# A change to a kernel

A Trainium2 kernel in raw Bass. Each change is traced through the code before it is run; then its result is given, and at the end why.

## The inputs

From the reference program:

~~~python
D_MODEL = 1024
BATCH = 1
SEQ = 256
DEPTH = 2
N_META = 16
HEAD_DIM = 64
N_Q_HEADS = 8
N_KV_HEADS = 2
GROUP = N_Q_HEADS // N_KV_HEADS
ATTN_WIDTH = N_Q_HEADS * HEAD_DIM
KV_WIDTH = N_KV_HEADS * HEAD_DIM
WINDOW = 128
BLOCK = 128
CONV_CH = D_MODEL // 2
CONV_WIDTH = 31
N_BUCKETS = 32
MAX_DISTANCE = 128
D_FF = 2816
N_EXPERTS = 8
TOP_K = 2
D_EXPERT = 1408
N_DENSE = (DEPTH + 1) // 2
N_MOE = DEPTH // 2
ALPHA = (2 * DEPTH) ** 0.25
BETA = (8 * DEPTH) ** -0.25
LN_EPS = 1e-5
Q_END = ATTN_WIDTH
K_END = Q_END + KV_WIDTH
V_END = K_END + KV_WIDTH
GLU_END = V_END + 2 * CONV_CH
GA_END = GLU_END + D_MODEL
GC_END = GA_END + D_MODEL
IN_WIDTH = GC_END
GRID_W = 64
CTX_LEN = 256
N_MIXERS = 2
N_HEADS = 16
HEAD_DIM_2 = D_MODEL // N_HEADS
NA_KH = 8
NA_KW = 16
NA_QCB = NA_KW
NA_KCB = 2 * NA_KW
WA_KV_HEADS = 4
WA_GROUPS = N_HEADS // WA_KV_HEADS
WA_WINDOW = 128
WA_BLOCK = 128
FFN_RES = 0.5
ROPE_BASE = 10000.0
N_MOD = 9
ALPHA_2 = (2 * DEPTH) ** 0.25
NEG_INF = -1e30
def setup_inputs(seed=0):
    out = dict(first_inputs(seed))
    for name, value in second_inputs(seed + 1).items():
        if name != "x":
            out[name + "_2"] = value
    return out
def setup_inputs(seed=0):
    import zlib
    import numpy as np
    out = dict(_drawn_inputs(seed))
    spreads = {}
    factors = {'conv_b': 4.659,
     'conv_ln_g': 14.112,
     'conv_ln_b': 26.286,
     'sinks': 23.664,
     'ctx_2': 121.39,
     'b_mod_2': 7.934,
     'na_rpb_2': 64.0,
     'wa_sinks_2': 143.894,
     'rel_bias': 2.817,
     'c_ctx_2': 3.21}
    for name, (base, spread) in spreads.items():
        noise = np.random.default_rng([zlib.crc32(name.encode()), seed]).standard_normal(out[name].shape)
        drawn = base * np.exp(spread * noise) if base else spread * noise
        out[name] = __import__('jax').numpy.asarray(drawn.astype(out[name].dtype))
    for name, factor in factors.items():
        out[name] = (out[name] * factor).astype(out[name].dtype)
    return out
~~~

## The kernel

This version passes the check below. Parts that the changes do not touch are left out, as marked.

~~~python
import math
from contextlib import ExitStack, nullcontext
import numpy as np
import concourse.bass as bass
import concourse.mybir as mybir
F32 = mybir.dt.float32
F32R = mybir.dt.float32r
U32 = mybir.dt.uint32
ACT = mybir.ActivationFunctionType
ALU = mybir.AluOpType
AX_X = mybir.AxisListType.X
P = 128
D = 1024
KC = D // P
NMETA, SEQ, CTX = 16, 256, 256
# ... lines 16 to 23 left out
D_EXP = 1408
KH = D_EXP // P
DOWN_CUT = 6
N_EXP = 8
CONVC = 512
KCV = CONVC // P
TAPS = 31
# ... lines 31 to 35 left out
PIECES = 2
PIECE_SLOTS = 4
PIECE_W = 1024
AHEAD = 2
BANK_SETS = 4
LAT, CTXT, BOTH = (NMETA, SEQ), (L1, CTX), (NMETA, T2)
FIRST_UPS = 8
W_STEP = 2048
WIN_TILES = [3, 4, 5, 6, 0, 1, 2] + list(range(7, 15))
CONV_FROM, CONV_TAPS = 4, 3
MOD_STEPS = 2 * 9 * D // 256
MOD_PER_EXPERT = MOD_STEPS // N_EXP
# ... lines 48 to 58 left out
V_DW = V_CB + 8
V_BM = V_DW + 2 * KCV * TAPS
V_END = V_BM + 144
# ... lines 62 to 95 left out
class Phase:
    def __init__(self, name, prev, n_iter, kinds, cols, last, steps=None):
        self.steps = steps
        self.name, self.n_iter, self.kinds, self.cols, self.n, self.last = name, n_iter, kinds, cols, len(kinds), last
# ... lines 100 to 110 left out
    def piece(self, i, s, h):
        return self.p0 + PIECES * s + h + i * self.pieces
    def piece_slot(self, s, h):
        return (PIECES * s + h) % PIECE_SLOTS
    def evacs(self, kind, i, s):
        if kind == "d":
            return self.d0 + self.kinds[:s].count("d") + i * self.kinds.count("d")
        return self.a0 + s - self.kinds[:s].count("d") + i * (self.n - self.kinds.count("d"))
# ... lines 119 to 139 left out
        before = self.prev if isinstance(i, int) and i == 0 else self
        follow = before.pieces - 1 - max(x for x in range(before.pieces) if x % PIECE_SLOTS == q)
        return self.piece(i, 0, 0) - follow
    def bank_user(self, i, s):
        if s >= BANK_SETS:
            kind = self.kinds[s - BANK_SETS]
            return kind, self.evacs(kind, i, s - BANK_SETS + 1)
        kind = self.kinds[-1]
        after = self.n - 1 - max(x for x in range(self.n) if x % BANK_SETS == s)
        assert set(self.kinds[self.n - BANK_SETS:]) == {kind}
        return kind, self.evacs(kind, i, 0) - after
def expert_steps(first_ups, sweeps):
    lat_ctx = [LAT, CTXT]
    steps = [("u", 0, k, r) for r in lat_ctx for k in range(first_ups)]
# ... lines 154 to 160 left out
def plan():
    ph = {}
    prev = None
    full, down = [W_STEP] * KH, [D_EXP] * KC
    def add(name, n_iter, kinds, cols=None, steps=None):
        nonlocal prev
# ... lines 167 to 176 stand in the diff
        add(f"wout{i}", 1, "dddd")
# ... lines 178 to 184 stand in the diff
    add_steps("wo0", "d", linear_steps(list(range(4)) * 2, [LAT] * 4 + [CTXT] * 4))
    add_steps("fb0", "d", expert_steps(FIRST_UPS, True))
    add_steps("fa1", "d", expert_steps(FIRST_UPS, True))
    add_steps("waqkv", "a", linear_steps(list(range(6)) + [4, 5], [LAT] * 6 + [CTXT] * 2))
    add("wo1", 1, "dddd")
    add("fb1", 2, "d" * 19, full + down)
    return ph
class HalfNorm:
# ... lines 193 to 196 left out
        self.c0 = (LAT, CTXT)[half][0]
# ... lines 198 to 203 left out
    def base(self, c=0):
# ... lines 205 to 213 left out
def half_norms(ph):
    long = dict(var=3, rstd=3, make={4: (0, 3, 0, 1), 5: (3, 5, 1, 3), 6: (5, 7, 3, 5), 7: (7, 8, 5, 8)})
    up = dict(var=2, rstd=2, make={3: (0, 2, 0, 1), 4: (2, 4, 1, 3), 5: (4, 6, 3, 5), 6: (6, 8, 5, 8)})
    short = dict(var=2, rstd=2, make={2: (0, 2, 0, 1), 3: (2, 8, 1, 8)})
    six = dict(var=2, rstd=2, make={3: (0, 3, 0, 2), 4: (3, 6, 2, 5), 5: (6, 8, 5, 8)})
    last = {n: ph[n].n - KC for n in ("fa0", "fb0", "fa1")}
# ... lines 220 to 223 left out
class Tally:
    def __init__(self, sem):
        self.sem, self.n, self.off = sem, 0, 0
    def inc(self, ins, by=1):
        self.n += by
        ins.then_inc(self.sem, by)
        return ins
    @property
    def value(self):
        return self.n + self.off
def build(nc, ins, out):
    ph = plan()
# ... lines 236 to 242 left out
    with ctx:
        def sb(name, shape, dt=F32, where=None):
            return (where or ctx).enter_context(nc.sbuf_tensor(name, shape, dt))
        def sem(name):
            return ctx.enter_context(nc.semaphore(name))
        RAW = sb("RAW", [P, RAW_SLOTS, W_STEP])
        WH = [sb(f"WH{h}", [P, PIECE_W], F32R) for h in range(PIECE_SLOTS)]
        WL = [sb(f"WL{h}", [P, PIECE_W], F32R) for h in range(PIECE_SLOTS)]
        H = sb("H", [P, KC, TALL])
# ... lines 252 to 258 stand in the diff
        VEC = sb("VEC", [P, V_END])
        MOD = sb("MOD", [P, 2, MOD_STEPS, 2])
        RT = sb("RT", [P, KC, N_EXP])
        CC = sb("CC", [P, KC, 2])
        SCF = sb("SCF", [P, KC, 2])
# ... lines 264 to 276 left out
        MX8 = sb("MX8", [P, 2, 8])
        IX8 = sb("IX8", [P, 2, 8], U32)
        IXF = sb("IXF", [P, 2, 8])
# ... lines 280 to 285 stand in the diff
            HIDH = sb("HIDH", [P, KH, T2], F32R, region)
# ... lines 287 to 294 stand in the diff
            QKV = sb("QKV", [P, 24, T2], where=region)
            NB = sb("NB", [P, 2, 2, SEQ], where=region)
            QS2 = sb("QS2", [P, 2, T2], where=region)
            SB2 = sb("SB2", [P, 4, T2], where=region)
            PT2 = sb("PT2", [P, 2, T2], where=region)
            OS2 = sb("OS2", [P, 4, P], where=region)
        with ExitStack() as region:
# ... lines 302 to 312 left out
            with ExitStack() as sub:
                Q1 = sb("Q1", [P, 6, L1], where=sub)
                B1 = [sb(f"B1_{q}", [P, 8, n], where=sub) for q, n in enumerate((NMETA, NMETA + P, L1))]
            with ExitStack() as sub:
                MIXH = sb("MIXH", [P, KC, L1], F32R, sub)
                MIXL = sb("MIXL", [P, KC, L1], F32R, sub)
        PS = [ctx.enter_context(nc.psum_tensor(f"PS{b}", [P, 512], F32)) for b in range(8)]
# ... lines 320 to 326 stand in the diff
        s_vec = sem("s_vec")
        s_btab = sem("s_btab")
        s_x = sem("s_x")
        s_raw = [sem(f"s_raw{r}") for r in range(RAW_SLOTS)]
        s_hi = sem("s_hi")
        s_lo = sem("s_lo")
# ... lines 333 to 338 stand in the diff
        s_ms = sem("s_ms")
        s_uh = sem("s_uh")
        s_ul = sem("s_ul")
# ... lines 342 to 353 left out
        s_dve = sem("s_dve")
# ... lines 355 to 385 left out
        s_silc = sem("s_silc")
# ... lines 387 to 412 left out
        LN_BASE, base = {}, 0
# ... lines 414 to 420 left out
        SIL_BASE, base = {}, 0
# ... lines 422 to 424 left out
        HID_BASE, base = {}, 0
# ... lines 426 to 485 left out
        def multiplied(eng, p, i, s):
            eng.wait_ge(s_pc, p.piece(i, s, PIECES - 1) + 1)
# ... lines 488 to 492 left out
        def freed(a, it, u, ring):
            base = a.unit0 + it * a.units
# ... lines 495 to 501 left out
        def reach(eng, sm, value):
            if not (isinstance(value, int) and value <= 0):
                eng.wait_ge(sm, value)
        def vec(col, n=1):
            return VEC[:, col:col + n]
        def mod(layer, idx, c, s):
            t = layer * 72 + idx * KC + c
# ... lines 509 to 515 stand in the diff
        def up_number(p, s):
            return sum(t == "u" for t, _, _, _ in p.steps[:s])
        def hid_made(p, s):
            _, e, _, r = p.steps[s]
            return [max(up_number(p, x) for x, (t, e2, k2, r2) in enumerate(p.steps)
                        if t == "u" and e2 == e and k2 == k and r2[0] < r[0] + r[1] and r[0] < r2[0] + r2[1]) + 1 for k in range(KH)]
# ... lines 522 to 524 left out
        def _(sp):
            def load(p, i, s, src):
                if not (p.prev is None and s < RAW_SLOTS):
                    sp.wait_ge(s_lo, p.raw_user(i, s))
                sp.dma_start(RAW[:, s % RAW_SLOTS, 0:p.cols[s]], src).then_inc(s_raw[s % RAW_SLOTS], 16)
            def straight(name, w, k0=0):
# ... lines 531 to 546 stand in the diff
                iterate(sp, p, body)
            def bias_tiles(layer):
                if layer == 0:
                    sp.wait_ge(s_browd, 32)
                sp.wait_ge(s_pc, ph[f"win{layer}"].p0)
# ... lines 552 to 558 left out
            for i in range(DEPTH):
                if i == 0:
                    sp.dma_start(H[:, :, 0:L1], ins["tokens"]).then_inc(s_x, 16)
                for s, t in enumerate(WIN_TILES):
                    load(ph[f"win{i}"], 0, s, ins["w_in"][i][t])
                bias_tiles(i)
                if i == 0:
                    sp.dma_start(H[:, :, L1:TALL], ins["ctx"]).then_inc(s_x, 16)
                straight(f"proj{i}", ins["w_proj"][i])
                straight(f"wout{i}", ins["w_out"][i])
# ... lines 569 to 575 stand in the diff
                    load(p, 0, s, ins["w_gu" if t == "u" else "w_dn"][e0 + e, k])
            for i in range(DEPTH):
                in_steps(f"fa{i}", 2 + N_EXP + 4 * i)
                w, p = (ins["w_wa"], ph["waqkv"]) if i else (ins["w_na"], ph["naqkv"])
                for s, (_, _, k, _) in enumerate(p.steps):
                    load(p, 0, s, w[k])
# ... lines 582 to 586 left out
                if i == 0:
                    a = atts["na"]
                    sp.wait_ge(s_nas, 16 * 64)
                    sp.wait_ge(s_pc, ph["naqkv"].p0)
# ... lines 591 to 600 left out
                else:
                    experts("fb1", 2 + N_EXP + 6)
            sp.wait_ge(s_ln, LN_BASE["2b1"] + KC)
            sp.dma_start(out, H[:, :, NMETA:L1]).then_inc(s_out, 16)
            sp.wait_ge(s_out, 16)
        @block.gpsimd
        def _(pool):
# ... lines 608 to 613 stand in the diff
                for qr in range(4):
                    for h in range(16):
                        src = bass.AP(tensor=rpb_rows.tensor,
# ... lines 617 to 620 left out
            def bias_row_copies(layer):
                if layer == 0:
# ... lines 623 to 625 left out
                    pool.dma_start(bias_rows, bias_row.to_broadcast([8, P, 2 * BW])).then_inc(s_browd, 16)
# ... lines 627 to 631 left out
            def conv(layer, c0, n):
                pool.wait_ge(s_evd, ph[f"win{layer}"].evacs("d", 0, 4))
# ... lines 634 to 636 left out
                def product(w):
                    pool.tensor_scalar(PT1[:, w % 2, 0:n], HPAD[:, c, c0 + w:c0 + w + n],
                                       vec(V_DW + (layer * KCV + c) * TAPS + w), None, ALU.mult).then_inc(s_pcv, 1)
                pool.tensor_scalar(y, HPAD[:, c, c0:c0 + n], vec(V_DW + (layer * KCV + c) * TAPS),
                                   vec(V_CB + 4 * layer + c), ALU.mult, ALU.add).then_inc(s_pcv, 1)
                product(1)
                for w in range(1, TAPS):
                    pool.wait_ge(s_pcv, steps0 + 2 * w)
                    pool.tensor_tensor(y, y, PT1[:, w % 2, 0:n], ALU.add).then_inc(s_pcv, 1)
                    if w + 1 < TAPS:
                        product(w + 1)
            for i in range(DEPTH):
                if i == 1:
                    pool.wait_ge(s_pc, ph["win1"].p0)
# ... lines 651 to 659 left out
                pool.wait_ge(s_eva, ph[f"win{i}"].evacs("a", 0, 7))
                pool.wait_ge(s_zero, i + 1)
                for loop in pairs_of_heads(pool, a, a.inner):
                    with loop as it:
# ... lines 664 to 669 stand in the diff
                    if c >= 4:
                        pool.wait_ge(s_ul, KC * U_IDX[name] + c - 3)
                    for st, (t0, nt) in enumerate(STREAM):
                        if t0 < NMETA + n:
                            last = pool.tensor_scalar(TMP[:, c % 4, t0 - NMETA:t0 - NMETA + nt], H[:, c, t0:t0 + nt],
                                                      mod(layer, idx + 1, c, st), mod(layer, idx, c, st), ALU.mult, ALU.add)
                    last.then_inc(s_um, 1)
            def tables():
                for hn in halves[::2]:
                    t = (hn.layer * 72 + hn.idx * KC) // 2
                    for st in range(2):
                        sh = MOD[:, st, t:t + KC // 2, :].rearrange("p a b -> p (a b)")
                        up = MOD[:, st, t + KC // 2:t + KC, :].rearrange("p a b -> p (a b)")
# ... lines 683 to 686 left out
                for hn in halves[::2]:
# ... lines 688 to 691 left out
                    pool.tensor_scalar(GA[:, hn.table, :], vec(hn.gcol, 2 * KC), ALPHA, None, ALU.mult).then_inc(s_tab, 1)
            def half_sums(hn):
                s1, s2, cols = TMP[:, 0, hn.t], TMP[:, 1, hn.t], slice(hn.c0, hn.c0 + SEQ)
                per = KC - 1
                pool.wait_ge(s_evd, hn.chunk_ready(1))
                pool.tensor_tensor(s1, H[:, 0, cols], H[:, 1, cols], ALU.add).then_inc(s_s1p, 1)
# ... lines 698 to 703 left out
                for c in range(2, KC):
                    pool.wait_ge(s_hsq, hn.base(c + 1))
                    pool.wait_ge(s_s2p, per * hn.q + c - 1)
                    slot, at = hn.square(c)
# ... lines 708 to 762 left out
        def _(pe):
            def piece_product(p, i, s, h, groups, arrives=None):
                pe.wait_ge(s_lo, p.piece(i, s, h) + 1)
                slot = p.piece_slot(s, h)
# ... lines 767 to 769 left out
                for g, x in order:
                    ps, terms, opens, closes = groups[g]
# ... lines 772 to 778 left out
                last.then_inc(s_pc, 1)
            def begin(p, i, s):
                if s >= BANK_SETS or p.n_iter > 1:
                    kind, count = p.bank_user(i, s)
                    pe.wait_ge(s_evd if kind == "d" else s_eva, count)
            def all_evacuated(p):
                if p.a0:
                    pe.wait_ge(s_eva, p.a0)
                if p.d0:
                    pe.wait_ge(s_evd, p.d0)
            def pair_step(p, i, s, xh, xl, u=None):
                begin(p, i, s)
# ... lines 791 to 814 stand in the diff
                p = ph[name]
                all_evacuated(p)
                def body(i):
# ... lines 818 to 833 stand in the diff
                if j == hn.mean:
                    pe.wait_ge(s_s1p, (KC - 1) * (hn.q + 1))
                    pe.matmul(PS[5][:, 0:SEQ], ONES[:, :], TMP[:, 0, hn.t], start=True, stop=True).then_inc(s_hm, 1)
                if j == hn.var:
                    pe.wait_ge(s_s2p, (KC - 1) * (hn.q + 1))
                    pe.matmul(PS[7][:, 0:SEQ], ONES[:, :], TMP[:, 1, hn.t], start=True, stop=True).then_inc(s_hv, 1)
# ... lines 840 to 950 left out
            for i in range(DEPTH):
# ... lines 952 to 962 left out
                for s in range(p.n):
                    if s >= 2:
                        pe.wait_ge(s_evd, p.evacs("d", 0, s - 1))
# ... lines 966 to 974 left out
                if i == 1:
# ... lines 976 to 982 left out
                    for t in range(2):
                        for e in range(N_EXP):
                            last = pe.matmul(PS[4 + e // 2][:, (e % 2) * SEQ + t * P:(e % 2) * SEQ + (t + 1) * P],
# ... lines 986 to 1001 stand in the diff
            in_steps("naqkv")
            pe.wait_ge(s_eva, ph["naqkv"].evacs("a", 1, 0))
            attention("na")
# ... lines 1005 to 1009 left out
            pe.wait_ge(s_eva, ph["waqkv"].evacs("a", 1, 0))
# ... lines 1011 to 1023 left out
        def _(act):
            act.dma_start(VEC[:, :], ins["vectors"]).then_inc(s_vec, 16)
# ... lines 1026 to 1033 left out
            def high(p, i, s, h):
# ... lines 1035 to 1037 left out
                slot = p.piece_slot(s, h)
# ... lines 1039 to 1041 left out
            def ahead(p, i, s, pieces=range(PIECES)):
                later = p.step_ahead(i, s)
                for h in pieces if later else ():
                    high(*later, h)
            def norm(name, src, dst, gcol, c0, n, func=ACT.Identity, u=None):
                b0, cs = LN_BASE[name], (KCV if name.startswith("cv") else KC)
                for c in range(cs):
# ... lines 1049 to 1051 left out
                    act.activation(TMP[:, c % 4, 0:n], src[:, c, c0:c0 + n], ACT.Square).then_inc(s_sq, 1)
# ... lines 1053 to 1062 left out
            def plain_u(name, c0, n, ln):
                def make(c):
                    act.wait_ge(s_ln, LN_BASE[ln] + c + 1)
                    act.activation(UH[:, c, c0:c0 + n], H[:, c, c0:c0 + n], ACT.Copy).then_inc(s_uh, 1)
                return 1, make
            def modulated_u(name, c0, n):
                def make(c):
                    act.wait_ge(s_um, UM_IDX[name] * KC + c + 1)
                    act.activation(UH[:, c, c0:c0 + n], TMP[:, c % 4, 0:n], ACT.Copy).then_inc(s_uh, 1)
                return 2, make
            def scale_h(name, c0, n):
                act.wait_ge(s_ul, KC * (U_IDX[name] + 1))
# ... lines 1075 to 1080 stand in the diff
                    s = 0
                    for k in range(KH):
                        ahead(p, i, s, (0,))
                        multiplied(act, p, i, s)
                        if k >= 2:
                            act.wait_ge(s_hidl, HID_BASE[name] + k - 1 + i * KH)
                        act.activation(SIL[:, k % 2, 0:n], PS[2 * (s % BANK_SETS)][:, 0:n], ACT.Silu).then_inc(s_sil, 1)
                        if k < KH - 1:
                            ahead(p, i, s, (1,))
                        act.wait_ge(s_evd, p.evacs("d", i, s + 1))
                        act.activation(HIDH[:, k, 0:n], HT[:, k % 2, 0:n], ACT.Copy).then_inc(s_hid, 1)
# ... lines 1092 to 1114 stand in the diff
                multiplied(act, p, i, s)
                act.activation(dsts[0], PS[2 * (s % BANK_SETS)][:, 0:n], ACT.Copy, scale=scale)
                act.activation(dsts[1], PS[2 * (s % BANK_SETS) + 1][:, 0:n], ACT.Copy, scale=scale).then_inc(s_eva, 1)
                ahead(p, i, s, (1,))
            def attention(name):
# ... lines 1120 to 1133 left out
                def copy_turned(it, u):
# ... lines 1135 to 1138 left out
                    if nq == P and all(a.vt[j][1] == P for j in tiles):
                        act.activation(a.pt[:, u % 2, 0:len(tiles) * P], PS[3 + u % 2][:, 0:len(tiles) * P],
                                       ACT.Copy).then_inc(s_pt, 1)
# ... lines 1142 to 1189 left out
            for i in range(DEPTH):
                c0, n = (0, L1) if i == 0 else (NMETA, SEQ)
                p = ph[f"win{i}"]
                for s in range(4):
# ... lines 1194 to 1197 left out
                    act.activation(TMP[:, s % 2, 0:L1], PS[2 * (s % BANK_SETS) + 1][:, 0:L1], ACT.Sigmoid).then_inc(s_sil, 1)
# ... lines 1199 to 1201 left out
                for s in range(7, 15):
# ... lines 1203 to 1206 left out
                    last.then_inc(s_eva, 1)
# ... lines 1208 to 1210 left out
                for c in range(KCV):
                    act.wait_ge(s_ln, LN_BASE[f"cv{i}"] + c + 1)
                    act.activation(UH[:, 4 + c, c0:c0 + n], CONV[:, c, c0:c0 + n], ACT.Copy).then_inc(s_mixh, 1)
                p = ph[f"proj{i}"]
                for s in range(4):
                    ahead(p, 0, s)
                    for m in range(2):
                        act.wait_ge(s_mix, KC * i + 2 * s + m + 1)
                        act.activation(MIXH[:, 2 * s + m, c0:c0 + n], TMP[:, 2 + m, 0:n], ACT.Copy).then_inc(s_mixh, 1)
# ... lines 1220 to 1222 left out
                nm = "moe" if i else "ffn"
                norm(f"a{i}", H, H, V_LN1 + 16 * i, c0, n, u=plain_u(nm, c0, n, f"a{i}"))
                scale_h(nm, c0, n)
# ... lines 1226 to 1242 stand in the diff
                cols = slice(hn.c0, hn.c0 + SEQ)
                for c in range(*hn.squares.get(j, (0, 0))):
                    act.wait_ge(s_ctr, hn.base(c + 1))
                    if c >= 4:
                        act.wait_ge(s_s2p, (KC - 1) * hn.q + max(c - 4, 1))
                    slot, at = hn.square(c)
                    act.activation(TMP[:, slot, at], H[:, c, cols], ACT.Square).then_inc(s_hsq, 1)
# ... lines 1250 to 1252 left out
                for c in range(*hn.make.get(j, (0, 0))[0:2]):
                    act.wait_ge(s_hva, hn.base(c + 1))
                    act.activation(UH[:, c, cols], TMP[:, 2 + c % 2, hn.t], ACT.Identity,
                                   bias=AB[:, hn.table, hn.half, 1, c:c + 1]).then_inc(s_uh, 1)
            def in_steps(name, copies=None):
                p = ph[name]
                for s, (t, _, k, (c0, n)) in enumerate(p.steps):
                    if copies:
# ... lines 1261 to 1264 left out
                        act.activation(dsts[1], pair_banks(p, s)[1], ACT.Copy, scale=scale).then_inc(s_eva, 1)
# ... lines 1266 to 1305 left out
        def _(dve):
            own = Tally(s_dve)
# ... lines 1308 to 1321 left out
            def low(p, i, s, h):
                lo, hi = bounds(p, s, h)
                slot = p.piece_slot(s, h)
# ... lines 1325 to 1327 left out
            def ahead(p, i, s, pieces=range(PIECES)):
                later = p.step_ahead(i, s)
                for h in pieces if later else ():
                    low(*later, h)
            def norm(name, src, c0, n, u=None):
                b0, cs = LN_BASE[name], (KCV if name.startswith("cv") else KC)
                dve.wait_ge(s_mean, LN_IDX[name] + 1)
                for c in range(cs):
                    x = src[:, c, c0:c0 + n]
                    dve.tensor_tensor(x, x, PS[0][:, 0:n], ALU.subtract).then_inc(s_xc, 1)
# ... lines 1338 to 1341 left out
                for c in range(cs + lag):
                    if c < cs:
                        x = src[:, c, c0:c0 + n]
                        dve.tensor_tensor(x, x, RSTD[:, 0:n], ALU.mult).then_inc(s_nrm, 1)
                    if c >= lag and make:
                        make(c - lag)
            def low_u(name, c0, n):
                modulated = name in UM_IDX
                def make(c):
                    dve.wait_ge(s_uh, KC * U_IDX[name] + c + 1)
                    full = TMP[:, c % 4, 0:n] if modulated else H[:, c, c0:c0 + n]
                    dve.tensor_tensor(UL[:, c, c0:c0 + n], full, UH[:, c, c0:c0 + n].bitcast(F32),
                                      ALU.subtract).then_inc(s_ul, 1)
                return (3 if modulated else 2), make
            def experts(name, c0, n, gate=None):
                p = ph[name]
                moe = name == "moe"
                dve.wait_ge(s_hs, S_IDX[name] + 1)
                def body(i):
                    s = 0
                    for k in range(KH):
# ... lines 1363 to 1370 stand in the diff
                        dve.wait_ge(s_evd, p.evacs("d", i, s + 1))
                        dve.tensor_tensor(HIDL[:, k, 0:n], HT[:, k % 2, 0:n], HIDH[:, k, 0:n].bitcast(F32),
                                          ALU.subtract).then_inc(s_hidl, 1)
# ... lines 1374 to 1382 stand in the diff
                        elif m == KC - 1:
                            ahead(p, i, s - 1, (0,))
                        multiplied(dve, p, i, s)
                        ps = PS[2 * (s % BANK_SETS)]
                        if m == 0:
                            dve.wait_ge(s_evd, p.evacs("d", i, s))
                        if moe:
# ... lines 1390 to 1392 left out
                            dve.tensor_tensor(x, x, HT[:, m % 2, 0:n], ALU.add).then_inc(s_evd, 1)
                        elif gate is None:
                            x = H[:, m, c0:c0 + n]
                            dve.tensor_tensor(x, x, ps[:, 0:n], ALU.add).then_inc(s_evd, 1)
# ... lines 1397 to 1416 left out
            def attention(name):
# ... lines 1418 to 1421 left out
                def biased(it, u):
# ... lines 1423 to 1427 left out
                    ps = PS[u % 3]
# ... lines 1429 to 1501 left out
            for i in range(DEPTH):
# ... lines 1503 to 1524 left out
                for s in range(4):
                    ahead(p, 0, s, (0,))
                    multiplied(dve, p, 0, s)
                    for m in range(2):
                        c = 2 * s + m
                        ps = [PS[4 * (s % 2) + 2 * m + b][:, 0:n] for b in range(2)]
# ... lines 1531 to 1543 left out
                for s in range(4):
# ... lines 1545 to 1549 left out
                    last.then_inc(s_evd, 1)
# ... lines 1551 to 1553 left out
                if i == 1:
# ... lines 1555 to 1560 left out
                    dve.tensor_tensor(GT[:, :, 0:1], MX8[:, :, 1:2], MX8[:, :, 0:1], ALU.subtract).then_inc(s_gate, 1)
# ... lines 1562 to 1565 left out
                    for t in range(2):
                        for r, oh in enumerate((OH1, OH2)):
                            link(dve.tensor_scalar(oh[:, t, :], CST[:, C_IOTA:C_IOTA + 8], IXF[:, t, r:r + 1],
                                                   GT[:, t, 2 + r:3 + r], ALU.is_equal, ALU.mult))
                    link(dve.tensor_tensor(OH1[:, :, :], OH1[:, :, :], OH2[:, :, :], ALU.add))
                    for t in range(2):
# ... lines 1572 to 1599 stand in the diff
                            dve.tensor_scalar(m, m, *((1.0, None, ALU.add) if idx in (1, 4, 7) else (0.5, None, ALU.mult)))\
                                .then_inc(s_mod, 1)
                    dve.wait_ge(s_mod, 10)
                norm(f"b{i}", H, c0, n, low_u("fa0", NMETA, T2) if i else low_u("win1", 0, L1))
            def half_norm(hn, j):
                cols = slice(hn.c0, hn.c0 + SEQ)
                if j in hn.centre:
                    dve.wait_ge(s_hm, hn.q + 1)
                    for c in range(*hn.centre[j]):
                        x = H[:, c, cols]
                        dve.tensor_tensor(x, x, PS[5][:, 0:SEQ], ALU.subtract).then_inc(s_ctr, 1)
# ... lines 1611 to 1615 left out
                while v < v1 or u < u1:
                    if v < v1 and v < u + 2:
                        if v >= 2:
                            dve.wait_ge(s_ul, hn.u + v - 1)
                        dve.scalar_tensor_tensor(TMP[:, 2 + v % 2, hn.t], H[:, v, cols], AB[:, hn.table, hn.half, 0, v:v + 1],
                                                 RSTD[:, hn.t], ALU.mult, ALU.mult).then_inc(s_hva, 1)
                        v += 1
                    else:
                        dve.wait_ge(s_uh, hn.u + u + 1)
                        dve.scalar_tensor_tensor(UL[:, u, cols], TMP[:, 2 + u % 2, hn.t], AB[:, hn.table, hn.half, 1, u:u + 1],
                                                 UH[:, u, cols].bitcast(F32), ALU.add, ALU.subtract).then_inc(s_ul, 1)
# ... lines 1627 to 1632 left out
            def in_steps(name, gate, residuals):
                p = ph[name]
                for s, (t, _, k, (c0, n)) in enumerate(p.steps):
# ... lines 1636 to 1638 left out
                    ps = PS[2 * (s % BANK_SETS)]
# ... lines 1640 to 1715 left out
    both = np.stack([g, u], 2).reshape(e, KC, P, 2, KH, P)
# ... lines 1717 to 1780 left out
def kernel(**inputs):
# ... lines 1782 to 1785 left out
    ins = {k: nc.dram_tensor(f"in_{k}", a.shape, F32, kind="ExternalInput").ap() for k, a in arrays.items()}
# ... lines 1787 to 1791 left out
~~~

## The check

Each version is built for the chip and then run in the instruction-level simulator with its race detector on. The run must end, and the outputs must be finite and agree with the reference within bounds. A version can fail by a data race, a semaphore race, a deadlock, NaN or inf, wrong values, a read of memory that it has not written, or a refusal by the build. The simulator fills memory that was never written with NaN and refuses most reads of bytes that still belong to an earlier tile.

## Change 1, to the kernel above

~~~diff
--- before.py
+++ after.py
@@ -167,10 +167,6 @@
         prev = ph[name] = Phase(name, prev, n_iter, kinds, cols or [W_STEP] * len(kinds), name == "fb1", steps)
     def add_steps(name, kind, steps):
         add(name, 1, kind * len(steps), [W_STEP if t == "u" else D_EXP for t, _, _, _ in steps], steps)
-    moe_kinds, moe_cols = "", []
-    for k in range(KH):
-        moe_kinds += "d" + ("a" if k < MOD_PER_EXPERT else "")
-        moe_cols += [W_STEP] * (2 if k < MOD_PER_EXPERT else 1)
     for i in range(2):
         add(f"win{i}", 1, "dddd" + "aaa" + "a" * 8)
         add(f"proj{i}", 1, "dddd")
@@ -178,7 +174,7 @@
         if i == 0:
             add("ffn", 2, "d" * 19, full + down)
         else:
-            add("moe", N_EXP, moe_kinds + "d" * 8, moe_cols + down)
+            add("moe", N_EXP, "d" * 19, full + down)
     eight = list(range(8))
     add_steps("fa0", "d", expert_steps(0, True))
     add_steps("naqkv", "a", linear_steps(eight * 2 + list(range(8, 12)), [LAT] * 8 + [CTXT] * 8 + [BOTH] * 4))
@@ -252,7 +248,7 @@
         UH = sb("UH", [P, KC, TALL], F32R)
         UL = sb("UL", [P, KC, TALL], F32R)
         TMP = sb("TMP", [P, 4, T2])
-        MLD = TMP[0:MOD_STEPS, 0:2, :].rearrange("p a (b n) -> p (a b) n", b=2)
+        MLD = TMP[0:MOD_STEPS, :, :].rearrange("p a (b n) -> p (a b) n", b=2)
         STD = sb("STD", [P, T2])
         RSTD = sb("RSTD", [P, T2])
         CST = sb("CST", [P, C_END])
@@ -280,6 +276,7 @@
         OH1 = sb("OH1", [P, 2, 8])
         OH2 = sb("OH2", [P, 2, 8])
         GT = sb("GT", [P, 2, 4])
+        FREE = sb("FREE", [P, 2])
         AB = sb("AB", [P, 4, 2, 2, KC])
         GA = sb("GA", [P, 4, 2 * KC])
         with ExitStack() as region:
@@ -287,8 +284,8 @@
             HIDL = sb("HIDL", [P, KH, T2], F32R, region)
             SILHT = sb("SILHT", [P, 4, T2], where=region)
             CB = sb("CB", [P, N_EXP, SEQ], where=region)
-            SC4 = sb("SC4", [P, KC, 32, 4], F32R, region)
-            MROW = sb("MROW", [4, 2, 256], where=region)
+            MROW = sb("MROW", [P, 2, 256], where=region)
+            MRAW = sb("MRAW", [P, 2, W_STEP // 2], where=region)
         SIL, HT = SILHT[:, 0:2, :], SILHT[:, 2:4, :]
         CBB = SILHT[:, :, :].rearrange("p a b -> p (a b)").rearrange("p (t e c) -> p t e c", t=2, e=N_EXP)
         with ExitStack() as region:
@@ -320,7 +317,7 @@
         bias_row = nc.dram_tensor("bias_row", (8, 1, 2 * BW), F32, kind="Internal").ap()
         bias_rows = nc.dram_tensor("bias_rows", (8, P, 2 * BW), F32, kind="Internal").ap()
         rpb_rows = nc.dram_tensor("rpb_rows", (64, RPB_LEN), F32, kind="Internal").ap()
-        mod_rows = nc.dram_tensor("mod_rows", (4, MOD_STEPS, 256), F32, kind="Internal").ap()
+        mod_rows = nc.dram_tensor("mod_rows", (4, 2, MOD_STEPS, 256), F32, kind="Internal").ap()
         na_bias = nc.dram_tensor("na_bias", (8, 2, 64, 2, 2, SEQ), F32, kind="Internal").ap()
         IDENT = CST[:, C_ID:C_ID + P]
         s_const = sem("s_const")
@@ -333,6 +330,9 @@
         s_pc = sem("s_pc")
         s_mr = [sem(f"s_mr{b}") for b in range(2)]
         s_mrl = sem("s_mrl")
+        s_mw = [sem(f"s_mw{b}") for b in range(2)]
+        s_mpc = sem("s_mpc")
+        s_mev = sem("s_mev")
         s_mrt = sem("s_mrt")
         s_eva = sem("s_eva")
         s_evd = sem("s_evd")
@@ -509,7 +509,7 @@
             return MOD[:, s, t // 2, t % 2:t % 2 + 1]
         STREAM = [(NMETA, SEQ), (L1, CTX)]
         def pair_banks(p, s):
-            b, (c0, n) = 2 * (s % BANK_SETS), p.steps[s][3]
+            b, n = 2 * (s % BANK_SETS), p.steps[s][3][1] if p.steps else SEQ
             return [PS[b][:, 0:n], PS[b][:, n:2 * n] if n == SEQ else PS[b + 1][:, 0:n]]
         def streams_of(r):
             return [(st, t0, nt) for st, (t0, nt) in enumerate(STREAM) if r[0] <= t0 < r[0] + r[1]]
@@ -531,16 +531,13 @@
                 p = ph[name]
                 for s in range(p.n):
                     load(p, 0, s, w[k0 + s])
-            def experts(name, e0, with_mod=False):
+            def experts(name, e0):
                 p = ph[name]
                 def body(i):
                     s = 0
                     for k in range(KH):
                         load(p, i, s, ins["w_gu"][i + e0, k])
                         s += 1
-                        if with_mod and k < MOD_PER_EXPERT:
-                            load(p, i, s, ins["w_mod"][i * MOD_PER_EXPERT + k])
-                            s += 1
                     for m in range(KC):
                         load(p, i, s, ins["w_dn"][i + e0, m])
                         s += 1
@@ -569,7 +566,7 @@
                 if i == 0:
                     experts("ffn", 0)
                 else:
-                    experts("moe", 2, True)
+                    experts("moe", 2)
             def in_steps(name, e0):
                 p = ph[name]
                 for s, (t, e, k, _) in enumerate(p.steps):
@@ -608,6 +605,8 @@
             pool.memset(ONES[:, :], 1.0 / D).then_inc(s_ms, 1)
             pool.memset(ONESC[:, :], 1.0 / CONVC).then_inc(s_ms, 1)
             pool.memset(EPST[:, :], EPS).then_inc(s_ms, 1)
+            pool.memset(FREE[:, 0:1], 0.0).then_inc(s_mpc, 2)
+            pool.memset(FREE[:, 1:2], 0.0).then_inc(s_mev, 2)
             def window_bias():
                 pool.dma_start(rpb_rows, ins["na_rpb"].to_broadcast([64, RPB_LEN])).then_inc(s_rpb, 16)
                 pool.wait_ge(s_rpb, 16)
@@ -664,6 +663,13 @@
                         for half in range(2):
                             stage_queries(a, it, half, Q1, 0, L1)
             window_bias()
+            pool.wait_ge(s_pc, ph["moe"].p0)
+            with pool.Fori(0, N_EXP) as i:
+                for k in range(MOD_PER_EXPERT):
+                    for b in range(2):
+                        pool.wait_ge(s_mpc, i * (2 * MOD_PER_EXPERT) + 2 * k + b + 1)
+                        pool.dma_start(MRAW[:, b, :], ins["w_mod"][i * MOD_PER_EXPERT + k][:, b * 1024:(b + 1) * 1024])\
+                            .then_inc(s_mw[b], 16)
             def modulate(name, ln, layer, idx, n):
                 for c in range(KC):
                     pool.wait_ge(s_ln, LN_BASE[ln] + c + 1)
@@ -791,24 +797,22 @@
                 for h in range(PIECES):
                     groups = []
                     for j in range(2):
-                        if p.steps:
-                            ps, shared = pair_banks(p, s)[j], p.steps[s][3][1] == SEQ
+                        if p.steps or p.name == "moe":
+                            ps, shared = pair_banks(p, s)[j], not p.steps or p.steps[s][3][1] == SEQ
                         else:
                             ps, shared = PS[2 * (s % BANK_SETS) + j][:, 0:xh(0).shape[1]], False
                         groups.append((ps, [(x * 256 + j * P, xh(4 * h + x), xl(4 * h + x)) for x in range(4)],
                                        h == 0 and not (shared and j), h == 1 and not (shared and j == 0)))
                     piece_product(p, i, s, h, groups, None if u is None else (s_ul, [KC * u + 4 * h + x + 1 for x in range(4)]))
-            def mod_step(p, i, s):
-                begin(p, i, s)
-                for h in range(PIECES):
-                    pe.wait_ge(s_lo, p.piece(i, s, h) + 1)
-                    slot = p.piece_slot(s, h)
-                    for x in range(4):
-                        for w in (WH, WL):
-                            last = pe.matmul(PS[2 * (s % BANK_SETS)][:, 0:256], SC4[:, 4 * h + x, :, :].rearrange("p a b -> p (a b)"),
-                                             w[slot][:, x * 256:(x + 1) * 256], start=(h == 0 and x == 0 and w is WH),
-                                             stop=(h == 1 and x == 3 and w is WL))
-                    last.then_inc(s_pc, 1)
+            def mod_half(i, s):
+                k, b = divmod(s, 2)
+                if b == 0:
+                    pe.wait_ge(s_mev, i * MOD_PER_EXPERT + k + 1)
+                pe.wait_ge(s_mw[b], (i * MOD_PER_EXPERT + k + 1) * 16)
+                for g in range(4):
+                    last = pe.matmul(PS[1 + 2 * (k % 2)][32 * g:32 * g + 2, 0:256], SCF[:, 4 * b + g, :],
+                                     MRAW[:, b, g * 256:(g + 1) * 256], start=b == 0, stop=b == 1)
+                last.then_inc(s_mpc, 1)
             def chunks(t, c0, n):
                 return lambda k: t[:, k, c0:c0 + n]
             def experts(name, c0, n):
@@ -818,16 +822,17 @@
                     s = 0
                     for k in range(KH):
                         pair_step(p, i, s, chunks(UH, c0, n), chunks(UL, c0, n), U_IDX[name] if k == 0 else None)
+                        if name == "moe":
+                            mod_half(i, s)
                         s += 1
-                        if p.kinds[s] == "a":
-                            mod_step(p, i, s)
-                            s += 1
                     for m in range(KC):
                         begin(p, i, s)
                         for h, ks in enumerate((range(DOWN_CUT), range(DOWN_CUT, KH))):
                             terms = [((k - ks[0]) * P, HIDH[:, k, 0:n], HIDL[:, k, 0:n]) for k in ks]
                             made = (s_hidl, [HID_BASE[name] + k + 1 + i * KH for k in ks]) if m == 0 else None
                             piece_product(p, i, s, h, [(PS[2 * (s % BANK_SETS)][:, 0:n], terms, h == 0, h == 1)], made)
+                        if name == "moe" and s < 2 * MOD_PER_EXPERT:
+                            mod_half(i, s)
                         s += 1
                 iterate(pe, p, body)
             def half_sum(hn, j):
@@ -986,16 +991,18 @@
                                              CBB[:, t, e, :], IDENT, start=True, stop=True)
                     last.then_inc(s_cbp, 1)
                     pe.wait_ge(s_cb, 4)
-                    pe.wait_ge(s_silc, 3)
+                    pe.wait_ge(s_silc, 1)
                 experts("moe" if i else "ffn", c0, n)
                 nm = "moe" if i else "ffn"
                 if i == 1:
                     pe.wait_ge(s_mrl, 16)
                     pe.wait_ge(s_evd, ph["fa0"].d0)
                     for j in range(2):
-                        for r in range(4):
-                            last = pe.transpose(PS[3 + j][:, r * MOD_STEPS:(r + 1) * MOD_STEPS],
-                                                MLD[:, r, j * P:(j + 1) * P], IDENT[0:MOD_STEPS, 0:MOD_STEPS])
+                        for g in range(4):
+                            for st in range(2):
+                                last = pe.transpose(PS[2 + 2 * (g // 2) + j][:, (2 * (g % 2) + st) * MOD_STEPS:
+                                                                             (2 * (g % 2) + st + 1) * MOD_STEPS],
+                                                    MLD[:, 2 * g + st, j * P:(j + 1) * P], IDENT[0:MOD_STEPS, 0:MOD_STEPS])
                     last.then_inc(s_mrt, 1)
                 norm(f"b{i}", H, ONES, c0, n, s_evd, lambda c: ph[nm].evacs("d", ph[nm].n_iter, 0) - KC + c + 1)
             in_steps("fa0")
@@ -1075,6 +1082,15 @@
                 if name == "moe":
                     act.wait_ge(s_rt, 1)
                 act.mul(H[:, :, c0:c0 + n], H[:, :, c0:c0 + n], ALPHA).then_inc(s_hs, 1)
+            def mod_out(i, k):
+                act.wait_ge(s_mpc, i * (2 * MOD_PER_EXPERT) + 2 * k + 4)
+                if k >= 2:
+                    act.wait_ge(s_mr[k % 2], (i * len(range(k % 2, MOD_PER_EXPERT, 2)) + k // 2) * 64)
+                act.activation(MROW[:, k % 2, :], PS[1 + 2 * (k % 2)][:, 0:256], ACT.Copy).then_inc(s_mev, 1)
+                act.wait_ge(s_mev, i * MOD_PER_EXPERT + k + 3)
+                for g in range(4):
+                    act.dma_start(mod_rows[g, :, i * MOD_PER_EXPERT + k, :], MROW[32 * g:32 * g + 2, k % 2, :])\
+                        .then_inc(s_mr[k % 2], 16)
             def experts(name, n):
                 p = ph[name]
                 def body(i):
@@ -1092,23 +1108,16 @@
                         if k == KH - 1:
                             ahead(p, i, s, (1,))
                         s += 1
-                        if p.kinds[s] == "a":
-                            ahead(p, i, s, (0,))
-                            multiplied(act, p, i, s)
-                            uses = len(range(k % 2, MOD_PER_EXPERT, 2))
-                            if k >= 2:
-                                act.wait_ge(s_mr[k % 2], (i * uses + k // 2) * 16)
-                            act.activation(MROW[:, k % 2, :], PS[2 * (s % BANK_SETS)][0:4, 0:256], ACT.Copy).then_inc(s_eva, 1)
-                            act.wait_ge(s_eva, p.evacs("a", i, s + 1))
-                            act.dma_start(mod_rows[:, i * MOD_PER_EXPERT + k, :], MROW[:, k % 2, :]).then_inc(s_mr[k % 2], 16)
-                            ahead(p, i, s, (1,))
-                            s += 1
+                        if name == "moe" and k % 2 == 0 and k:
+                            mod_out(i, k // 2 - 1)
                     for m in range(KC):
                         ahead(p, i, s)
+                        if name == "moe" and s % 2 == 0:
+                            mod_out(i, s // 2 - 1)
                         s += 1
-                    if "a" in p.kinds:
+                    if name == "moe":
                         for b in range(2):
-                            act.wait_ge(s_mr[b], (i + 1) * 16 * len(range(b, MOD_PER_EXPERT, 2)))
+                            act.wait_ge(s_mr[b], (i + 1) * 64 * len(range(b, MOD_PER_EXPERT, 2)))
                 iterate(act, p, body)
             def copy_step(p, i, s, dsts, n, scale=1.0):
                 ahead(p, i, s, (0,))
@@ -1226,17 +1235,13 @@
                 if i == 1:
                     act.wait_ge(s_gate, 1)
                     act.activation(GT[:, :, 1:2], GT[:, :, 0:1], ACT.Exp).then_inc(s_gexp, 1)
-                    act.wait_ge(s_silc, 1)
-                    for k in range(KC):
-                        last = act.activation(SC4[:, k, :, 0:2], SCF[:, k:k + 1, :].to_broadcast([P, 32, 2]), ACT.Copy)
-                    last.then_inc(s_silc, 1)
                     act.wait_ge(s_cbp, 1)
                     for b in range(4):
                         act.activation(CB[:, 2 * b:2 * b + 2, :].rearrange("p a t -> p (a t)"), PS[4 + b][:, :],
                                        ACT.Copy).then_inc(s_cb, 1)
                 experts(nm, n)
                 if i == 1:
-                    act.dma_start(MLD[:, :, :], mod_rows.rearrange("r t n -> t r n")).then_inc(s_mrl, 16)
+                    act.dma_start(MLD[:, :, :], mod_rows.rearrange("g r t n -> t (g r) n")).then_inc(s_mrl, 16)
                 norm(f"b{i}", H, H, V_LN2 + 16 * i, c0, n,
                      u=modulated_u("fa0", NMETA, T2) if i else plain_u("win1", 0, L1, "b0"))
             def half_norm(hn, j):
@@ -1363,8 +1368,8 @@
                         ahead(p, i, s, (0,))
                         multiplied(dve, p, i, s)
                         dve.wait_ge(s_sil, SIL_BASE[name] + k + 1 + i * KH)
-                        dve.tensor_tensor(HT[:, k % 2, 0:n], SIL[:, k % 2, 0:n], PS[2 * (s % BANK_SETS) + 1][:, 0:n],
-                                          ALU.mult).then_inc(s_evd, 1)
+                        up = pair_banks(p, s)[1] if moe else PS[2 * (s % BANK_SETS) + 1][:, 0:n]
+                        dve.tensor_tensor(HT[:, k % 2, 0:n], SIL[:, k % 2, 0:n], up, ALU.mult).then_inc(s_evd, 1)
                         if k < KH - 1:
                             ahead(p, i, s, (1,))
                         dve.wait_ge(s_hid, HID_BASE[name] + k + 1 + i * KH)
@@ -1374,9 +1379,6 @@
                         if k == KH - 1:
                             ahead(p, i, s, (1,))
                         s += 1
-                        if p.kinds[s] == "a":
-                            ahead(p, i, s)
-                            s += 1
                     for m in range(KC):
                         if m < KC - 2:
                             ahead(p, i, s, (0,))
@@ -1572,28 +1574,19 @@
                         last = dve.tensor_copy(CBB[:, t, :, :], OH1[:, t, :].rearrange("p (e a) -> p e a", a=1)
                                                .to_broadcast([P, N_EXP, P]))
                     last.then_inc(s_gate, 1)
-                    dve.wait_ge(s_silc, 2)
-                    for k in range(KC):
-                        last = dve.tensor_tensor(SC4[:, k, :, 2:4], SCF[:, k:k + 1, :].to_broadcast([P, 32, 2]),
-                                                 SC4[:, k, :, 0:2].bitcast(F32), ALU.subtract)
-                    last.then_inc(s_silc, 1)
                     dve.wait_ge(s_cb, 4)
                 experts(nm, c0, n)
                 dve.wait_ge(s_evd, ph[nm].evacs("d", ph[nm].n_iter, 0))
                 if i == 1:
                     dve.wait_ge(s_mrt, 1)
-                    for st in range(2):
-                        for j in range(2):
-                            turned = PS[3 + j]
-                            own.inc(dve.tensor_tensor(MOD[:, st, :, j], turned[:, st * MOD_STEPS:(st + 1) * MOD_STEPS],
-                                                      VEC[:, V_BM + j:V_BM + 2 * MOD_STEPS:2], ALU.add))
-                    dve.wait_ge(s_dve, own.value)
-                    for st in range(2):
-                        for j in range(2):
-                            turned = PS[3 + j]
-                            own.inc(dve.tensor_tensor(MOD[:, st, :, j], MOD[:, st, :, j],
-                                                      turned[:, (2 + st) * MOD_STEPS:(3 + st) * MOD_STEPS], ALU.add))
-                    dve.wait_ge(s_dve, own.value)
+                    for g in range(4):
+                        for st in range(2):
+                            for j in range(2):
+                                turned = PS[2 + 2 * (g // 2) + j][:, (2 * (g % 2) + st) * MOD_STEPS:
+                                                                  (2 * (g % 2) + st + 1) * MOD_STEPS]
+                                base = MOD[:, st, :, j] if g else VEC[:, V_BM + j:V_BM + 2 * MOD_STEPS:2]
+                                own.inc(dve.tensor_tensor(MOD[:, st, :, j], turned, base, ALU.add))
+                        dve.wait_ge(s_dve, own.value)
                     for l in range(2):
                         for idx in (1, 4, 7, 2, 8):
                             m = MOD[:, :, l * 36 + idx * 4:l * 36 + idx * 4 + 4, :]
~~~

### Trace

1. Hunks in order.
- plan: "moe" becomes 11 up and 8 down steps, all "d", 19 in total.
- MLD: now spans all four TMP slots, 8 rows of 256 per partition.
- FREE added. SC4 dropped, MROW widened to 128 partitions, MRAW `[P, 2, 1024]` added.
- mod_rows: now (4, 2, 72, 256). New semaphores s_mw[2], s_mpc, s_mev.
- pair_banks: 256 columns when a phase has no steps.
- SP: no w_mod loads. Pool: two memsets with increments of 2, then a loop loading MRAW.
- PE: moe pairs share one bank; mod_half writes banks 1 and 3; s_silc wait becomes 1; 16 closing transposes go to banks 2 to 5.
- ACT: mod_out replaces the "a" step; drain counts in units of 64; SC4 build removed.
- DVE: up half comes from pair_banks; SC4 remainder removed; MOD is summed over four groups.

2. Space. The expert region after the change: HIDH and HIDL 11\*512\*4 = 22528 each, SILHT 8192, CB 8192, MROW 2048, MRAW 8192, together 71680 bytes. The QKV region: 49152 + 4096 + 4096 + 8192 + 4096 + 2048 = 71680. The expert region thus does not exceed the QKV one, and outside it only FREE adds 8 bytes. The grand total cannot be formed from the printed lines, and growth is tiny.

3. Shared up banks. A step uses bank 2\*(s%4), gate in columns 0:256, up in 256:512. Does a second start clear the first group's bits? `h == 0 and not (shared and j)` starts only j=0, and the up group finds its bits clear and overwrites. The Trainium skill's PSUM page allows this for disjoint columns. ACT reads `PS[2 * (s % BANK_SETS)][:, 0:n]`; DVE reads the other half after s_sil. Even banks only, so 1 and 3 are free of pair products.

4. Counts of halves. PE runs mod_half for s = 0..10 in the up loop and 11..17 in the down loop: 18 halves, k = 0..8. ACT runs mod_out after up k = 2,4,6,8,10 for indices 0..4, and at s = 12,14,16,18 for 5..8. Each occurs once.

5. MRAW ring. Pool waits `i*18 + 2*k + b + 1`. For half g counted globally this is g+1, and s_mpc starts at 2, so half g-2 must have finished. Trips: g=0 needs 1, g=2 needs 3, g=18 (i=1) needs 19. The count per expert, 18, is even, so slot b continues to match. PE waits `(i*9 + k + 1) * 16` on s_mw[b], the full count of that slot's loads. This ring is ordered.

6. mod_out inputs. It waits for `i*18 + 2*k + 4`: after half (k,1) the count is 2 + 18i + 2k + 2, the same. For i=0, k=0 it is 4; for k=8 it is 20. The data it reads are complete.

7. The copy reads all 128 partitions while matmuls write 32g and 32g+1 only. Are the other rows unwritten? `PS[2 * (s % BANK_SETS) + 1][:, 0:L1]` in win0 and win1 was filled by full products across banks 1 and 3, and clearing bits leaves data in place. Those rows hold finite old values and only `MROW[32 * g:32 * g + 2, ...]` leaves. Start partitions 0, 32, 64 and 96 are legal columns, and each group has its own quadrant.

8. Reuse of banks 1 and 3. PE gate: `pe.wait_ge(s_mev, i * MOD_PER_EXPERT + k + 1)`, with s_mev starting at 2. Within an expert: k=0 needs 1, k=1 needs 2, k=2 needs 3, which is the copy of k=0 out of bank 1. k=8 needs 9, the copy of k=6. Correct inside one expert.

9. Crossing to the next expert. The bank is `PS[1 + 2 * (k % 2)]`, with k restarting at 0, and nine steps is odd. Expert 0 ends with k=8 in bank 1; expert 1 starts with k=0 in bank 1 again. PE there needs s_mev >= 10. Eight copies (k=0..7) already give 2+8 = 10. The copy of k=8 raises it to 11. The gate therefore does not cover ACT's read of bank 1.

10. Could another wait order it? On ACT, k=8 is copied at s=18, after `ahead(p, i, s)` of that step. With `AHEAD = 2`, the high pieces for expert 1 step 0 belong to s=17, and those of step 1 to s=18, both issued before mod_out. PE at (1,0) waits in begin through bank_user: 18-16 = 2, so the evacuation of step 16 on s_evd, a DVE event. piece_product waits s_lo for pieces of (1,0), which depend on ACT work ahead of the copy. `U_IDX` waits are constants met long ago. s_mw[0] >= 160 comes from Pool, whose s_mpc wait is raised by PE itself. DVE's down steps wait on products and its own s_evd; lines 1390 to 1392 are unseen. `iterate` is also unseen; its per-engine bodies show no shared barrier.

11. So PE's first half of expert 1, `start=b == 0`, can write bank 1, quadrants 0 to 3, while `act.activation(MROW[:, 0, :], PS[1][:, 0:256], ...)` of expert 0 k=8 is pending. That copy may also be held back by `s_mr[0]` >= 256, four row stores of k=6 included. The same holds at all seven expert boundaries. The PSUM page calls two engines in one bank and quadrant a collision.

12. MROW at the boundary: the body's end waits s_mr[b] for `(i + 1) * 64 * 5` and `* 4`, so row stores are finished before slot 0 is rewritten. Inside, k=2 waits 64 on s_mr[0], k=8 waits 256. Fine.

13. Final sums. All row stores are drained before the MLD load, and s_mrl gates PE. Transposes put (g, st) at columns up to 288 of a bank, and the DVE sum starts with the bias at g=0 and waits after every g. The values are right. No deadlock appears: Pool's loads depend only on PE halves, and copies only on those.

14. Weighing: banks, counts and layout hold except the s_mev gate at expert boundaries, short by one because nine is odd. No printed line supplies the missing order, so a race detector should report PE's write against ACT's read of bank 1. Forecast: a data race.

Verdict before the run: it fails with a data race (chance of passing: 10 in 100).

### Result

The version failed with a data race.

~~~text
PsumBankConflict: PSUM bank conflict (core 0): PE WRITE(PS1) and the earlier Activation READ(PS1) both use PSUM bank 1, partitions 0-31, and nothing orders them: the earlier instruction is Activation instruction #713 and engine PE is only synchronized with Activation instructions through #710.
Prior Instruction I-20887 : ACT Activation wait:S[s_mr0]>=R[Activation_tmp_20884] out=[dt.float32@MROW_set:[[512, 128], [1, 256]]] in=[dt.float32@PS1_set:[[512, 128], [1, 256]], 0, 1, 0] func=ActivationFunctionType.Copy  update:S[s_mev]++1
Current Instruction I-6297 :  PE Matmult wait:S[s_mw0]>=R[PE_tmp_6294] out=[dt.float32@PS1_set:[[512, 2], [1, 256]]] in=[dt.float32@MRAW_set:[[2048, 128], [1, 256]], dt.float32@SCF_set:[[16, 128], [1, 2]]] start_tensor_calc=True stop_tensor_calc=False tile_size=(128, 32) tile_position=(0, 0) 
~~~

## Trying a fix

Steps 9 and 11 found it: Activation #713, the PS1 read behind `s_mr0`, is the `k=8` copy in `mod_out`; the PE write behind `s_mw0` is the next expert's first `mod_half`. The `s_mev` gate there needs one count more; `k=1` already has enough.

~~~diff
--- before.py
+++ after.py
@@ -808,5 +808,5 @@
                 k, b = divmod(s, 2)
                 if b == 0:
-                    pe.wait_ge(s_mev, i * MOD_PER_EXPERT + k + 1)
+                    pe.wait_ge(s_mev, i * MOD_PER_EXPERT + max(k, 1) + 1)
                 pe.wait_ge(s_mw[b], (i * MOD_PER_EXPERT + k + 1) * 16)
                 for g in range(4):
~~~

At `k=0` the gate becomes 9i + 2: the initial 2 for expert 0, and exactly the previous expert's ninth copy later. Other gates keep their right values. The copy waits only for halves already issued and for its own row stores, so PE's longer wait closes no cycle. `MROW` is drained per expert and `MRAW` has an even count. What remains is a fault hidden behind this one, perhaps in the closing transposes or left-out norm lines. Chance of passing: 85 in 100.

The patched version passed the check.

The run confirms that the longer `k=0` wait clears the reported conflict and that nothing hidden behind it fails, in the simulator; the patched version was not run on a chip. The patch cures the fault. PE's first half of each later expert now waits for the previous expert's ninth copy. The copy also stands behind ACT's earlier instructions, among them those of `ahead`, whose lines are partly left out; that the longer wait closes no cycle is therefore borne out by the finished run, not by the printed lines alone. For expert 0 the wait rises from 1 to 2, which one memset increment meets. The pass needed no other change.

## Why change 1 failed

The next write to a bank of a ring must be ordered after the last reader of that bank, also across a loop trip; here only the `s_mev` wait could do that. This follows from the PSUM page's rule that two engines be kept apart by bank and quadrant. Before the change `mod_step` called `begin`, whose `bank_user` numbers evacuations across iterations; `mod_half` left that for a formula with a fixed distance of two.

A chip could be harmed too. The PSUM page says that a TensorE write at the same time as a ScalarE read raises `PSUM_COLLISION`, and an early write would also replace sums not yet copied. Neither was run on a chip.

The trace in hindsight. The forecast was right. Step 9 decided it, and step 10 closed the other routes: `bank_user` gives a DVE evacuation of step 16, `s_mw[0]` needs 160, and the pieces of expert 1 step 0 come before the copy. It leaned on `step_ahead` and `iterate`, both left out, and noted only `iterate` and lines 1390 to 1392; the stop at #710 agrees with it. Step 13 says that the copies depend only on PE halves; they also wait for earlier row stores through `s_mr`, as step 11 has it, and the verdict does not turn on this. The pass of the patched version bears out, for the simulator, the space in step 2, the shared banks in step 3, the full-partition copy in step 7 and the final sums in step 13. The last three are not settled for the chip.

To carry over. When a two-bank ring restarts its index each loop trip and the trip has an odd number of steps, recount the reuse wait across the boundary, because the last and first steps share a bank and the distance is one, not two. Any ring needs the same recount when the number of steps in a trip is not a multiple of its banks, unless another wait already orders the reuse.
